# A change to a kernel

A Trainium2 kernel in raw Bass. Each change is traced through the code before it is run; then its result is given, and at the end why.

## The inputs

From the reference program:

~~~python
D_MODEL = 1024
BATCH = 1
SEQ = 512
DEPTH = 2
N_HEADS = 16
N_KV_HEADS = 2
HEAD_DIM = 64
GROUP = N_HEADS // N_KV_HEADS
ROT_DIM = HEAD_DIM // 4
ROPE_THETA = 500000.0
WINDOW = 128
BLOCK = 128
CONV_CH = D_MODEL // 2
CONV_WIDTH = 31
D_FF = -(-(8 * D_MODEL) // (3 * 256)) * 256
EPS = 1e-6
Q_W = N_HEADS * HEAD_DIM
KV_W = N_KV_HEADS * HEAD_DIM
IN_W = Q_W + 2 * KV_W + 2 * CONV_CH + 2 * D_MODEL
SPLITS = tuple(int(s) for s in np.cumsum([Q_W, KV_W, KV_W, CONV_CH, CONV_CH, D_MODEL])[:])
DEPTH_2 = 1
EXPAND = 2
D_MIX = EXPAND * D_MODEL
D_SSD = D_MIX // 2
D_SB = D_MIX - D_SSD
N_SSD_HEADS = D_SSD // HEAD_DIM
N_SB_HEADS = D_SB // HEAD_DIM
SSD_GROUPS = 2
SSD_STATE = 128
CONV_WIDTH_2 = 4
D_CONV = D_SSD + 2 * SSD_GROUPS * SSD_STATE
SSD_CHUNK = 128
SB_BLOCK = 128
D_FF_2 = -(-8 * D_MODEL // (3 * 256)) * 256
N_MOD = 6
IN_SPLITS = [int(s) for s in np.cumsum([D_SSD, D_CONV, N_SSD_HEADS, D_SB, D_SB])]
D_IN_PROJ = IN_SPLITS[-1] + D_SB
def setup_inputs(seed=0):
    out = dict(first_inputs(seed))
    for name, value in second_inputs(seed + 1).items():
        if name != "x":
            out[name + "_2"] = value
    return out
def setup_inputs(seed=0):
    import zlib
    import numpy as np
    out = dict(_drawn_inputs(seed))
    spreads = {}
    factors = {'norm_mix': 4.391,
     'q_norm': 8.0,
     'k_norm': 8.0,
     'sinks': 8.0,
     'conv_b': 2.93,
     'conv_ln_g': 5.027,
     'conv_ln_b': 5.571,
     'norm_ffn': 2.827,
     'b_ada_2': 5.878,
     'norm1_w_2': 8.0,
     'conv_b_2': 64.0,
     'd_skip_2': 200.0,
     'ssd_norm_w_2': 173.07,
     'q_norm_w_2': 80.627,
     'k_norm_w_2': 86.918,
     'norm2_w_2': 22.727}
    for name, (base, spread) in spreads.items():
        noise = np.random.default_rng([zlib.crc32(name.encode()), seed]).standard_normal(out[name].shape)
        drawn = base * np.exp(spread * noise) if base else spread * noise
        out[name] = __import__('jax').numpy.asarray(drawn.astype(out[name].dtype))
    for name, factor in factors.items():
        out[name] = (out[name] * factor).astype(out[name].dtype)
    return out
~~~

## The kernel

This version passes the check below. Parts that the changes do not touch are left out, as marked.

~~~python
import concourse.bass as bass
from concourse import mybir
from contextlib import ExitStack
F32, F32R, BF16, I32 = mybir.dt.float32, mybir.dt.float32r, mybir.dt.bfloat16, mybir.dt.int32
ACT, ALU = mybir.ActivationFunctionType, mybir.AluOpType
AX = mybir.AxisListType
P, T, D = 128, 512, 1024
KT = D // P
BLK = T // P
DEPTH = 2
HD, NH = 64, 16
FT = 22
# ... lines 13 to 15 left out
RW, RR = 4, 2
C_U, C_K, C_Q, C_V, C_GATE, C_CO, C_WO, C_GU, C_DN = 0, 8, 9, 17, 18, 34, 38, 46, 90
C_LAYER = 112
B_DT, B_XBC, B_Z, B_V, B_Q, B_K, B_WO, B_GU, B_DN = 0, 1, 13, 21, 29, 37, 45, 61, 105
# ... lines 20 to 22 left out
    at, out = 0, {}
# ... lines 24 to 29 left out
XT = 12
# ... lines 31 to 36 left out
def build(nc, x_t, stream, ada, params, consts, masks, out_t):
    ctx = ExitStack()
    with ctx:
        def sb(name, shape, dt=F32, on=ctx):
            return on.enter_context(nc.sbuf_tensor(name, shape, dt))
        def stage(name):
            return ctx.enter_context(nc.semaphore(name))
# ... lines 44 to 47 left out
        with ExitStack() as region:
            soft_hi, soft_lo = sb("soft_hi", [P, 2, 1280], F32R, region), sb("soft_lo", [P, 2, 1280], F32R, region)
            weight = sb("weight", [P, 2, 1280], F32, region)
            later_sum, earlier_sum, all_sum = (sb(n, [P, P], F32R, region) for n in ("later_sum", "earlier_sum", "all_sum"))
        hh, hl = sb("hh", [P, KT, T], F32R), sb("hl", [P, KT, T], F32R)
        raw = sb("raw", [P, RR, D])
        wh, wl = sb("wh", [P, RW, D], F32R), sb("wl", [P, RW, D], F32R)
        tmp = sb("tmp", [P, 6, T])
# ... lines 56 to 58 left out
        rstd, root = sb("rstd", [P, T]), sb("root", [P, T])
# ... lines 60 to 63 left out
        eps, q_gain, neg_a, rstd_col = small[:, 0:1], small[:, 1:2], small[:, 2:3], small[:, 3:7]
# ... lines 65 to 88 left out
        with ExitStack() as region:
            xc = sb("xc", [P, XT, T], F32, region)
            xg = sb("xg", [P, BLK, D], F32, region)
            z = sb("z", [P, KT, T], F32, region)
            cb = sb("cb", [P, 2, T], F32, region)
            carried = sb("carried", [P, 3, D], F32, region)
            with ExitStack() as before_heads:
                bn = sb("bn", [P, 2, BLK, P], F32, before_heads)
                xd = sb("xd", [P, D], F32, before_heads)
                pre = sb("pre", [P, 2, T + 3], F32, before_heads)
                dt_t = sb("dt_t", [P, T], F32, before_heads)
                to_end, whole = sb("to_end", [P, BLK, NH], F32, before_heads), sb("whole", [P, BLK, NH], F32, before_heads)
            sb("under_v2", [P, BLK, D], F32, region)
            acs_t = sb("acs_t", [P, T], F32, region)
            dt_acs = sb("dt_acs", [P, 2, BLK, NH], F32, region)
        with ExitStack() as region:
            sh_ = sb("ssd_h", [P, KT, T], F32R, region)
            sp1 = sb("sp1", [P, 2048], F32, region)
            sl_ = sb("ssd_l", [P, KT, T], F32R, region)
            q2, k2 = sb("q2", [P, KT, T], F32, region), sb("k2", [P, KT, T], F32, region)
            v2 = sb("v2", [P, BLK, D], F32, region)
            ls1 = sb("ls1", [P, 1280], F32, region)
        with ExitStack() as region:
            sb("under_oh", [P, 20, T], F32, region)
            oh, ol = sb("oh", [P, KT, T], F32R, region), sb("ol", [P, KT, T], F32R, region)
        bank = ctx.enter_context(nc.psum_tensor("bank", [P, 8, T], F32))
# ... lines 115 to 133 left out
        sq_ready, sq_used = stage("sq_ready"), stage("sq_used")
        root_ready, rstd_ready = stage("root_ready"), stage("rstd_ready")
        hh_ready, hl_ready = stage("hh_ready"), stage("hl_ready")
        x_new = stage("x_new")
        lin_free = stage("lin_free")
# ... lines 139 to 153 left out
        dt_log, neg_a_ready, dt_ready, dt_turned, dt_acs_ready = (stage(n) for n in ("dt_log", "neg_a_ready", "dt_ready", "dt_turned", "dt_acs_ready"))
# ... lines 155 to 157 left out
        run_ready, run_diff, run_exp, diff_exp = (stage(n) for n in ("run_ready", "run_diff", "run_exp", "diff_exp"))
        within_ready, across_ready, y_ready, y_out = (stage(n) for n in ("within_ready", "across_ready", "y_ready", "y_out"))
        y_normed, ssdh_ready, ssdl_ready = (stage(n) for n in ("y_normed", "ssdh_ready", "ssdl_ready"))
        blocks_ready, head_root, head_rstd, qk2_normed, v2_turned, v2_out = (stage(n) for n in ("blocks_ready", "head_root", "head_rstd", "qk2_normed", "v2_turned", "v2_out"))
# ... lines 162 to 167 stand in the diff
        square_sums = stage("square_sums")
        sum_ready = stage("sum_ready")
        down_ready = stage("down_ready")
# ... lines 171 to 186 left out
        ident, ones, swap, halves = cst_of("ident"), cst_of("ones"), cst_of("swap"), cst_of("halves")
        cos, sin = cst_of("cos"), cst_of("sin")
        minus_later, keep = cst_of("later"), cst_of("keep")
        minus_ones, head_blocks = keep, swap
        SQ_MIX, SQ_QK, SQ_LN, SQ_FFN, SQ_LAYER = 0, 8, 17, 21, 29
        M_U, M_K, M_KSPREAD, M_KSWAP, M_V, M_VT, M_GU, M_LAYER = 0, 8, 14, 17, 26, 28, 29, 73
# ... lines 193 to 196 left out
        ROOTS = 5
        KSUM, QSUM = 4, 16
        CB, MB, SB, RB = C_BLOCK2, DEPTH * M_LAYER, DEPTH * SQ_LAYER, ROOTS * DEPTH
        M_DT, M_XBC, M_Z, M_SQ, M_OUT = 0, 1, 13, 21, 37
        S_NORM1, S_SSD, S_HEADS, S_NORM2 = 0, 8, 16, 32
        N1, N2 = 2 * DEPTH, 2 * DEPTH + 1
        XN = 16 * DEPTH
        SSD_EARLY, SSD_STEP = 14, 6
# ... lines 205 to 214 left out
        PAIRS = NH // 2
        def piece(t, p, e):
            return 4 * t + 2 * p + e
        def ssd_blocks(t):
            return range(SSD_EARLY, 22) if t == 0 else range(SSD_STEP * t + 16, SSD_STEP * t + 22)
        def ssd_tile_after(t, i):
            n = ssd_blocks(t)[i] + 1
# ... lines 222 to 229 stand in the diff
        HEAD_FREE = {j: j - 3 if j < 14 else j - 1 for j in range(4, 16)} | {12: 9, 13: 10}
        SSD_BANK = {1: 7}
        MG2 = MB + M_OUT
        END_AT = 2 * BLK * NH
        acc_of = lambda i: bank[:, 4 + i % 3, :]
        half_cols = [slice(0, T // 2), slice(T // 2, T)]
        norm2_root = [bank[:, 5, half_cols[0]], bank[:, 6, half_cols[1]]]
        norm2_sum = [bank[:, 4, half_cols[0]], bank[:, 7, half_cols[1]]]
        norm1_squares = [xc[:, i, :] for i in range(KT)]
# ... lines 239 to 247 left out
        def _(sp):
# ... lines 249 to 253 left out
            for s in range(RR):
                sp.wait_ge(lo_ready, s + 1)
                sp.dma_start(raw[:, s, :], stream[RR + s]).then_inc(raw_in[s], 16)
# ... lines 257 to 259 left out
            with sp.Fori(1, passes) as i:
                for s in range(RR):
                    sp.wait_ge(lo_ready, i * RR + (s + 1))
                    sp.dma_start(raw[:, s, :], stream[bass.ds(i * RR + (s + RR), 1)].rearrange("a p n -> p (a n)")).then_inc(raw_in[s], 16)
            for c in range((passes + 1) * RR, N_CHUNKS):
                sp.wait_ge(lo_ready, c - RR + 1)
                sp.dma_start(raw[:, c % RR, :], stream[c]).then_inc(raw_in[c % RR], 16)
# ... lines 267 to 271 left out
        def _(pool):
            def rest(c, slot, raw_slot):
                pool.wait_ge(hi_ready, c + 1)
                nc.gpsimd.tensor_tensor(wl[:, slot, :], raw[:, raw_slot, :], wh[:, slot, :].bitcast(F32),
                                        ALU.subtract).then_inc(lo_ready, 1)
            def rests(first, end):
                passes = (end - first) // RW
                with pool.Fori(0, passes) as i:
                    for s in range(RW):
                        rest(i * RW + (first + s), (first + s) % RW, (first + s) % RR)
                for c in range(first + passes * RW, end):
                    rest(c, c % RW, c % RR)
# ... lines 284 to 294 left out
            done = 0
            for l in range(DEPTH):
                c0 = l * C_LAYER
                rests(done, c0 + C_U + 2 + RW)
                p = 0
                for i in range(C_U + 2, C_GATE + 16):
                    c = c0 + i
                    rest(c + RW, (c + RW) % RW, (c + RW) % RR)
# ... lines 303 to 305 left out
                        p += 1
                done = c0 + C_GATE + 16 + RW
            q0 = CB + B_Q
# ... lines 309 to 323 stand in the diff
            def join_third(t, e):
                pool.wait_ge(third_ready, 2 * t + e + 1)
                at = log1p[e][:, SB_AT[2] + P:SB_AT[2] + 2 * P]
# ... lines 327 to 352 left out
        def _(act):
            links = [0]
            def link(instruction):
                links[0] += 1
                instruction.then_inc(act_linked, 1)
                act.wait_ge(act_linked, links[0])
            af = nc.scalar.activation
            n_chunks = N_CHUNKS
            def round_chunk(c, wait_used=True):
                if isinstance(c, int) and c >= n_chunks:
                    return
                return round_slot(c, c % RW, c % RR, 16 * (c // RR + 1), wait_used)
# ... lines 365 to 369 left out
            def square(item, src):
                if item >= 2:
                    act.wait_ge(sq_used, item - 1)
                af(tmp[:, item % 2, :], src, ACT.Square).then_inc(sq_ready, 1)
            def root_of(item, dst, src, mean):
                act.wait_ge(sq_used, item)
                af(dst, src, ACT.Sqrt, bias=eps[0:src.shape[0], :], scale=mean).then_inc(root_ready, 1)
            def root_of_sum(n):
                act.wait_ge(sum_ready, n)
                af(root[:, :] if n <= N1 else bank[:, 5, :], bank[:, 4, :], ACT.Sqrt, bias=eps[:, :], scale=1.0 / D).then_inc(root_ready, 1)
            for j in range(4):
                act.dma_start(x[:, 2 * j:2 * j + 2, :], x_t[:, 2 * j:2 * j + 2, :]).then_inc(x_in[j], 16)
            def first_gained(t):
                act.wait_ge(x_in[t // 2], 16)
                af(hh[:, t, :], x[:, t, :], ACT.Copy, scale=par_l(0, "norm_mix", t)).then_inc(hh_ready, 1)
            def mix_square(t):
                af(q[:, t, :] if t else bank[:, 4, :], x[:, t, :], ACT.Square).then_inc(sq_ready, 1)
# ... lines 387 to 402 left out
            for l in range(DEPTH):
                c0, m0, s0 = l * C_LAYER, l * M_LAYER, l * SQ_LAYER
                if l:
                    for t in range(KT):
                        act.wait_ge(x_new, 16 * l - 8 + t + 1)
                        af(hh[:, t, :], x[:, t, :], ACT.Copy, scale=par_l(l, "norm_mix", t)).then_inc(hh_ready, 1)
# ... lines 409 to 414 left out
                def products(i):
                    for p in range(multiplied[0], multiplied[0] + PRODUCTS_AT[i]):
# ... lines 417 to 419 left out
                        if j == 0:
                            af(conv[:, t, :], glu[:, t, 0:T], ACT.Identity, bias=par_l(l, "conv_b", t), scale=w).then_inc(tap_ready, 1)
# ... lines 422 to 463 left out
                def exps(g):
# ... lines 465 to 470 left out
                    for i in range(4):
                        kv, at = i // 2, n * NH + 2 * (2 * j + i % 2) + i // 2
                        af(prob[:, g % 2, i, lo:], bank[:, b + kv, (i % 2) * 2 * P + lo:(i % 2 + 1) * 2 * P], ACT.Exp,
                           bias=neg_max[:, g % 2, i:i + 1], scale=q_scale[:, at:at + 1], accum_out=den[:, g % 2, i:i + 1])
# ... lines 475 to 537 left out
                for t in range(KT):
# ... lines 539 to 542 left out
                    af(hh[:, t, :], x[:, t, :], ACT.Copy, scale=par_l(l, "norm_ffn", t)).then_inc(hh_ready, 1)
# ... lines 544 to 570 left out
            def norm1_gain(t):
                af(norm1_gained[:, t, :], x[:, t, :], ACT.Copy, scale=mod_gain[:, 0, t:t + 1]).then_inc(gained, 1)
            def norm1_root_of(h):
                act.wait_ge(sum_ready, N1 + 1 + h)
                af(norm1_root[h], norm1_sum[h], ACT.Sqrt, bias=eps[:, :], scale=1.0 / D).then_inc(root_ready, 1)
            link(af(touched[:, :], eps[:, :], ACT.Sqrt))
            act.wait_ge(mod_ready, 2)
            for t in range(6):
                act.wait_ge(x_new, XN - 8 + t + 1)
                norm1_square(t, slice(0, T)).then_inc(sq_ready, 1)
# ... lines 581 to 584 left out
            norm1_square(7, half_cols[0]).then_inc(sq_ready, 1)
            norm1_root_of(0)
            for u in range(2 * KT):
# ... lines 588 to 590 left out
                if u == 0:
                    act.wait_ge(x_new, XN)
                    norm1_square(6, half_cols[1])
                    norm1_square(7, half_cols[1]).then_inc(sq_ready, 1)
# ... lines 595 to 600 left out
            af(neg_a[:, :], par_m("a_log"), ACT.Exp).then_inc(neg_a_ready, 1)
            def silu_xc(i):
                act.wait_ge(xc_conv, i + 1)
                af(xc[:, i, :], acc_of(i), ACT.Silu, bias=par_m("conv_b", i)).then_inc(xc_ready, 1)
            for i in range(XT + 1):
                act.wait_ge(used, CB + B_DT + i + 1)
                round_chunk(CB + B_DT + i + RW)
                if i == 3:
                    act.wait_ge(lin_free, MB + M_DT + 1)
                    link(af(acs_t[:, :], dt_t[:, :], ACT.Abs))
                    link(af(acs_t[:, :], acs_t[:, :], ACT.Exp, scale=-1.0))
                    af(acs_t[:, :], acs_t[:, :], ACT.Ln, bias=1.0).then_inc(dt_log, 1)
                if i == 11:
                    act.wait_ge(end_diff, 1)
                    af(whole[:, :, :].rearrange("p a b -> p (a b)"), bank[:, 7, END_AT:END_AT + BLK * NH], ACT.Exp)
                    af(to_end[:, :, :], to_end[:, :, :], ACT.Exp).then_inc(end_exp, 1)
                if i >= 3:
                    silu_xc(i - 3)
            silu_xc(XT - 2)
            silu_xc(XT - 1)
            def exp_within(t):
# ... lines 622 to 634 stand in the diff
                af(z[:, t, :], z[:, t, :], ACT.Silu).then_inc(z_ready, 1)
                if t == 0:
                    for g in range(2):
                        act.wait_ge(bn_turned, g + 1)
                        af(bn[:, g, :, :].rearrange("p a b -> p (a b)"), bank[:, 4 + g, :], ACT.Copy).then_inc(bn_out, 1)
            def copy_v(t):
                act.wait_ge(used, CB + B_V + t + 1)
                if t >= 2:
                    act.wait_ge(v2_turned, t - 1)
                af(v_tmp[t % 2][:, :], bank[:, 6, :], ACT.Copy).then_inc(v2_copied, 1)
                round_chunk(CB + B_V + t + RW)
            def put_v(t):
                act.wait_ge(v2_turned, t + 1)
                for b in range(BLK):
                    last = af(v2[:, b, t * P:t * P + P], bank[:, 7, b * P:b * P + P], ACT.Copy, scale=rstd_col[:, b:b + 1])
# ... lines 650 to 678 stand in the diff
                if t == 3:
                    head_square(0)
            def head_root_of(j):
                act.wait_ge(sq_used, SB + S_HEADS + j + 1)
                af(bank[:, HEAD_BANK[j], :], bank[:, HEAD_BANK[j], :], ACT.Sqrt, bias=eps[:, :], scale=1.0 / HD).then_inc(head_root, 1)
# ... lines 684 to 689 left out
            act.wait_ge(used, CB + B_WO + 1)
# ... lines 691 to 695 left out
            def log_of(t, p):
                for heads in [(0,), (1,)] if p else [(0, 1)]:
                    for e in heads:
                        act.wait_ge(abs_ready, piece(t, p, e) + 1)
                        af(log1p[e][:, part_at[p]], log1p[e][:, part_at[p]], ACT.Exp, scale=-1.0).then_inc(log_exp, 1)
                    for e in heads:
                        act.wait_ge(log_exp, piece(t, p, e) + 1)
                        af(log1p[e][:, part_at[p]], log1p[e][:, part_at[p]], ACT.Ln, bias=1.0).then_inc(log1p_ready, 1)
            def weights(t, p):
                for e in range(2):
                    act.wait_ge(cum_ready, piece(t, p, e) + 1)
                    af(weight[:, e, part_at[p]], logit[e][p], ACT.Exp).then_inc(weight_ready, 1)
            log_of(0, 0)
            for t in range(PAIRS):
# ... lines 710 to 718 left out
                for i in range(len(ssd_blocks(t))):
                    m = ssd_tile_after(t, i)
                    if m is not None:
                        act.wait_ge(used, CB + B_WO + m + 1)
# ... lines 723 to 726 left out
            def gain_of(t):
                af(x_gained[:, t, :], x[:, t, :], ACT.Copy, scale=mod_gain[:, 1, t:t + 1]).then_inc(gained, 1)
            def last_square(h):
                af(tmp[:, (SB + S_NORM2 + KT - 1) % 2, half_cols[h]], x[:, KT - 1, half_cols[h]], ACT.Square).then_inc(sq_ready, 1)
            def norm2_root_of(h):
                act.wait_ge(sum_ready, N2 + 2 + h)
                af(norm2_root[h], norm2_sum[h], ACT.Sqrt, bias=eps[:, :], scale=1.0 / D).then_inc(root_ready, 1)
# ... lines 734 to 738 left out
            act.wait_ge(sq_used, SB + S_NORM2 + KT - 2)
# ... lines 740 to 768 left out
        def _(dve):
# ... lines 770 to 772 left out
            def link(instruction):
                links[0] += 1
                instruction.then_inc(dve_linked, 1)
                dve.wait_ge(dve_linked, links[0])
            def invert(dst, src):
                roots[0] += 1
                dve.wait_ge(root_ready, roots[0])
                nc.vector.reciprocal(dst, src).then_inc(rstd_ready, 1)
                dve.wait_ge(rstd_ready, roots[0])
# ... lines 782 to 796 left out
            for l in range(DEPTH):
# ... lines 798 to 801 left out
                def mix_add(t):
                    item = l * SQ_LAYER + SQ_MIX
# ... lines 804 to 1100 left out
                def add_norm1_square(t):
                    dve.wait_ge(sq_ready, SB + S_NORM1 + t + 1)
# ... lines 1103 to 1131 left out
            def norm1_shifted(u):
                h, t = u // KT, u % KT
                dve.wait_ge(gained, t + 1)
                if t == 0:
                    dve.wait_ge(root_ready, RB + 1 + h)
# ... lines 1137 to 1139 left out
            def norm1_rest(u):
                h, t = u // KT, u % KT
                dve.wait_ge(hh_ready, 8 * N1 + u + 1)
                tt(hl[:, t, half_cols[h]], norm1_shift[u % 4], hh[:, t, half_cols[h]].bitcast(F32), ALU.subtract).then_inc(hl_ready, 1)
# ... lines 1144 to 1152 left out
            dve.wait_ge(used, CB + B_DT + 1)
# ... lines 1154 to 1156 left out
            for i in range(XT):
                s, acc = i % 2, acc_of(i)
                dve.wait_ge(used, CB + B_XBC + i + 1)
                tt(pre[:, s, 3:], bank[:, (MB + M_XBC + i) % 4, :], rstd[:, :], ALU.mult).then_inc(lin_free, 1)
                dve.wait_ge(lin_free, MB + M_XBC + i + 1)
                if i >= 3:
                    dve.wait_ge(xc_ready, i - 2)
                link(ts(acc, pre[:, s, 0:T], par_m("conv_w", 4 * i), None, ALU.mult))
                for j in range(1, 4):
                    last = stt(acc, pre[:, s, j:j + T], par_m("conv_w", 4 * i + j), acc, ALU.mult, ALU.add)
                    if j < 3:
                        link(last)
                last.then_inc(xc_conv, 1)
                if i == 2:
                    dve.wait_ge(dt_log, 1)
                    link(stt(dt_t[:, :], dt_t[:, :], 0.0, acs_t[:, :], ALU.max, ALU.add))
                    dve.wait_ge(neg_a_ready, 1)
                    link(ts(neg_a[:, :], neg_a[:, :], -1.0, None, ALU.mult))
# ... lines 1175 to 1181 stand in the diff
                if i == 8:
                    dve.wait_ge(end_ready, 1)
                    nc.vector.tensor_copy(rstd_col, bank[:, 7, RSTD_AT:RSTD_AT + BLK])
                    tt(to_end[:, :, :].rearrange("p a b -> p (a b)"), bank[:, 7, END_AT:END_AT + BLK * NH], acs_n.rearrange("p a b -> p (a b)"), ALU.subtract).then_inc(end_diff, 1)
            def scaled_z(t):
                dve.wait_ge(used, CB + B_Z + t + 1)
                tt(z[:, t, :], bank[:, (MB + M_Z + t) % 4, :], rstd[:, :], ALU.mult).then_inc(lin_free, 1)
            scaled_z(0)
            for g in range(2):
                dve.wait_ge(cb_ready, g + 1)
                tt(cb[:, g, :].rearrange("p (a b) -> p a b", a=BLK), bank[:, 6, :].rearrange("p (a b) -> p a b", a=BLK) if g == 0 else bank[:, 7, :].rearrange("p (a b) -> p a b", a=BLK),
                                 keep.unsqueeze(1).to_broadcast([P, BLK, P]), ALU.mult).then_inc(cb_out, 1)
            for u in range(8):
# ... lines 1195 to 1198 left out
                tt(xg[:, b, hf * T:hf * T + T].rearrange("p (a b) -> p a b", b=HD),
                                   bank[:, 4 + u % 4, :].rearrange("p (a b) -> p a b", b=HD),
                                   dt_n[:, b, 8 * hf:8 * hf + 8].unsqueeze(2).to_broadcast([P, 8, HD]), ALU.mult).then_inc(xg_ready, 1)
# ... lines 1202 to 1205 left out
            for b in range(3):
# ... lines 1207 to 1212 left out
                if b == 0:
                    nc.vector.tensor_copy(carried[:, 0, :], st).then_inc(state_out, 1)
                else:
                    dve.wait_ge(state_out, b)
                    link(tt(heads_of(carried[:, b, :]), heads_of(carried[:, b - 1, :]), per_head(whole[:, b, :]), ALU.mult))
                    tt(carried[:, b, :], carried[:, b, :], st, ALU.add).then_inc(state_out, 1)
            blocks_of = lambda ap: ap.rearrange("p (a b) -> p a b", a=BLK)
            def run_differences(t):
                dve.wait_ge(run_ready, t + 1)
                if t >= 2:
                    dve.wait_ge(y_ready, t - 1)
                for e in range(2):
                    h, dst = 2 * t + e, within[t % 2][e]
                    link(tt(blocks_of(dst), blocks_of(bank[:, e, :]), acs_n[:, :, h].unsqueeze(2).to_broadcast([P, BLK, P]), ALU.subtract))
                    ts(dst, dst, 0.0, None, ALU.min).then_inc(run_diff, 1)
            def finish_y(t):
                dve.wait_ge(y_ready, t + 1)
                dve.wait_ge(z_ready, t + 1)
                link(stt(xc[:, t, :], xc[:, t, :], par_m("d_skip", t), bank[:, 2 + t % 2, :], ALU.mult, ALU.add))
                tt(z[:, t, :], z[:, t, :], xc[:, t, :], ALU.mult).then_inc(y_out, 1)
# ... lines 1233 to 1237 left out
            dve.wait_ge(cb_out, 2)
            for t in range(KT):
                g = t // 4
                for e in range(2):
                    dve.wait_ge(diff_exp, 2 * t + e + 1)
# ... lines 1243 to 1249 stand in the diff
                    run_differences(t + 1)
                if t == 6:
                    invert(bank[:, 4, :], bank[:, 4, :])
# ... lines 1253 to 1255 left out
            def head_tile(i):
                if i < KT:
                    dve.wait_ge(ssdl_ready, i + 1)
                dve.wait_ge(used, CB + B_Q + i + 1)
                tt(q2[:, i, :] if i < 8 else k2[:, i - 8, :], bank[:, (MB + M_SQ + 1 + i) % 4, :], rstd[:, :], ALU.mult).then_inc(lin_free, 1)
            finish_y(KT - 1)
# ... lines 1262 to 1271 stand in the diff
                dst, gain = (q2[:, i, :], q_gain[:, :]) if i < 8 else (k2[:, i - 8, :], par_m("k_gain"))
                rstd_of = bank[:, HEAD_BANK[i], :]
                dve.wait_ge(head_root, i + 1)
# ... lines 1275 to 1282 left out
            def add_ssd(t):
                dve.wait_ge(used, CB + B_WO + t + 1)
# ... lines 1285 to 1289 left out
            nc.vector.tensor_copy(all_sum[:, :], minus_ones).then_inc(sums_ready, 1)
# ... lines 1291 to 1308 left out
            def heads_out(t):
                dve.wait_ge(oh_ready, t + 1)
                tt(ol[:, t, :], bank[:, 7, :], oh[:, t, :].bitcast(F32), ALU.subtract).then_inc(ol_ready, 1)
# ... lines 1312 to 1339 left out
            for t in range(KT - 1):
                dve.wait_ge(used, CB + B_WO + KT + t + 1)
# ... lines 1342 to 1346 left out
            def shifted(u):
                h, t = u // KT, u % KT
                dve.wait_ge(gained, KT + t + 1)
                if u == KT:
                    dve.wait_ge(root_ready, RB + 6)
# ... lines 1352 to 1354 left out
            def shifted_rest(u):
                h, t = u // KT, u % KT
                dve.wait_ge(hh_ready, 8 * N2 + 8 + u + 1)
                tt(hl[:, t, half_cols[h]], tmp[:, 2 + u % 4, half_cols[h]], hh[:, t, half_cols[h]].bitcast(F32), ALU.subtract).then_inc(hl_ready, 1)
            dve.wait_ge(half_ready, 1)
            last_x(0, (KT - 1) % 4).then_inc(x_half, 1)
            dve.wait_ge(root_ready, RB + 5)
# ... lines 1362 to 1365 left out
            dve.wait_ge(used, CB + B_WO + 2 * KT)
# ... lines 1367 to 1395 left out
        def _(pe):
            mm = nc.tensor.matmul
# ... lines 1398 to 1408 left out
            def sum_squares(item, dst, weights, start, stop):
                pe.wait_ge(sq_ready, item + 1)
                mm(dst, weights, tmp[:, item % 2, :], start=start, stop=stop).then_inc(sq_used, 1)
# ... lines 1412 to 1448 left out
            for l in range(DEPTH):
# ... lines 1450 to 1517 left out
                def scores(g):
# ... lines 1519 to 1532 left out
                    for i in range(2):
                        c = i * 2 * P
                        for kv in range(2):
                            half = slice(HD * kv, HD * kv + HD)
# ... lines 1537 to 1559 left out
                for g in range(16):
# ... lines 1561 to 1599 left out
                    for w in range(1 if n == 0 else 0, 2):
                        for kv in range(2):
                            half = slice(HD * kv, HD * kv + HD)
# ... lines 1603 to 1628 left out
                pe.wait_ge(root_ready, ROOTS * l + 5)
# ... lines 1630 to 1668 left out
            def norm1_sums(h):
                if h == 0:
                    pe.wait_ge(square_sums, 5)
                mm(norm1_sum[h], ones, norm1_squares[0][:, half_cols[h]], start=True, stop=False).then_inc(sq_used, 4)
                pe.wait_ge(sq_ready, SB + S_NORM1 + KT - 1 + h)
                mm(norm1_sum[h], ones, norm1_squares[6][:, half_cols[h]], start=False, stop=False)
                mm(norm1_sum[h], ones, norm1_squares[7][:, half_cols[h]], start=False, stop=True).then_inc(sum_ready, 1)
# ... lines 1676 to 1683 left out
            for u in range(2 * KT):
# ... lines 1685 to 1688 left out
                for i in range(2):
                    if u == 0:
                        pe.wait_ge(lo_ready, CB + i + 1)
# ... lines 1692 to 1695 left out
            for i in range(2, XT + 1):
                if i == 7:
                    pe.wait_ge(dt_ready, 1)
# ... lines 1699 to 1710 left out
            def turn_xs(u):
# ... lines 1712 to 1714 left out
                for i in range(4):
                    last = turn(bank[:, 4 + u % 4, i * P:i * P + P], xc[:, 4 * hf + i, b * P:b * P + P], ident)
                last.then_inc(xs_turned, 1)
            def states(b):
                pe.wait_ge(xd_ready, b + 1)
                if b >= 2:
                    pe.wait_ge(state_out, b - 1)
                if b == 0:
                    pe.wait_ge(xg_ready, 8)
# ... lines 1724 to 1739 stand in the diff
                    pe.wait_ge(xc_ready, XT)
                    for g in range(2):
                        for b in range(BLK):
                            last = turn(bank[:, 4 + g, b * P:b * P + P], xc[:, 8 + g, b * P:b * P + P], ident)
                        last.then_inc(bn_turned, 1)
                    pe.wait_ge(end_exp, 1)
                    for g in range(2):
                        for b in range(BLK):
                            at = slice(b * P, b * P + P)
                            last = mm(bank[:, 6 + g, at], xc[:, 8 + g, at], xc[:, 10 + g, at], start=True, stop=True)
# ... lines 1750 to 1755 left out
                if t == 3:
                    for u in range(4, 8):
                        turn_xs(u)
# ... lines 1759 to 1766 stand in the diff
                    pe.wait_ge(v2_out, t)
                for b in range(BLK):
                    last = turn(bank[:, 7, b * P:b * P + P], v_tmp[t % 2][:, b * P:b * P + P], ident)
                last.then_inc(v2_turned, 1)
            def half_v(h):
                t = h // 2
                c = CB + B_V + t
# ... lines 1774 to 1783 left out
            halves_of = [slice(0, HD), slice(HD, P)]
            for t in range(KT):
                half_v(2 * t)
                if t + 1 < KT:
# ... lines 1788 to 1793 stand in the diff
                    pe.wait_ge(lin_free, MB + M_SQ)
                if t >= 2:
                    pe.wait_ge(y_out, t - 1)
                pe.wait_ge(within_ready, 2 * t + 2)
                for b in range(BLK):
                    at = slice(b * P, b * P + P)
                    for e, half in enumerate(halves_of):
                        mm(bank[half, 2 + t % 2, at], xg[:, b, t * P + e * HD:t * P + e * HD + HD], within[t % 2][e][:, at],
                           start=b == 0, stop=b == 0, skip_group_check=True)
                pe.wait_ge(across_ready, 2 * t + 2)
# ... lines 1804 to 1814 stand in the diff
                if i >= 4:
                    pe.wait_ge(qk2_normed, HEAD_FREE[i])
# ... lines 1817 to 1835 stand in the diff
                    pe.wait_ge(lin_free, MB + M_SQ + i - 3)
                c = CB + B_Q + i
                tile(c, c % RW, (MB + M_SQ + 1 + i) % 4, hh, hl, between(i))
            def ssd_block(n):
                t, kk = n // KT, n % KT
                c = CB + B_WO + t
# ... lines 1842 to 1844 left out
                        pe.wait_ge(ssd_added, t if t > 2 else 1)
                    else:
                        pe.wait_ge(ssdl_ready, KT)
                        pe.wait_ge(qk2_normed, 11 + t)
# ... lines 1849 to 1858 stand in the diff
                    pe.wait_ge(qk2_normed, 16)
                    pe.wait_ge(lin_free, MB + M_OUT)
                else:
                    pe.wait_ge(weight_ready, piece(t - 1, p, 1) + 1)
                for j in part_keys[p]:
                    n = T - j * P
                    for e, half in enumerate(halves_of):
                        at = SB_BANK[e][j]
                        mm(flat[:, at:at + n], k2[half, t, j * P:j * P + P], q2[half, t, j * P:T], start=j != 3, stop=False, skip_group_check=True)
# ... lines 1868 to 1872 left out
            def later_sums(t, p, e):
# ... lines 1874 to 1893 left out
                sums(soft_lo[:, e, :]).then_inc(cum_ready, 1)
# ... lines 1895 to 1942 left out
            def norm2_squares(h):
                if h == 0:
                    pe.wait_ge(sq_used, SB + S_NORM2 + KT - 1)
                mm(norm2_sum[h], ones, root[:, half_cols[h]], start=True, stop=False)
                pe.wait_ge(sq_ready, SB + S_NORM2 + KT + h)
                mm(norm2_sum[h], ones, tmp[:, (SB + S_NORM2 + KT - 1) % 2, half_cols[h]], start=False, stop=True).then_inc(sum_ready, 1)
# ... lines 1949 to 2001 left out
        at = np.cumsum([0, NH * HD, P, P, CT * P, CT * P, D, D])
# ... lines 2003 to 2014 left out
    at = np.cumsum([0, D, XT * P, NH, D, D, D])
# ... lines 2016 to 2075 left out
~~~

## The check

Each version is built for the chip and then run in the instruction-level simulator with its race detector on. The run must end, and the outputs must be finite and agree with the reference within bounds. A version can fail by a data race, a semaphore race, a deadlock, NaN or inf, wrong values, a read of memory that it has not written, or a refusal by the build. The simulator fills memory that was never written with NaN and refuses most reads of bytes that still belong to an earlier tile. The race detector takes semaphore waits and drains, with what follows from them, as order. Queue order serves between TensorE's matmuls and transposes, except in the row-tile case below; on another engine it does not order a compute instruction's write after an earlier compute instruction's read, whatever the distance. It also counts as data races, when nothing orders them, two engines on one PSUM bank and 32-partition quadrant, reads included; two matmuls from different row tiles of one tiling mode into one bank and quadrant; and two Pool instructions in which different Q7 cores both read or both write the same 16 partitions, the cores being counted from each operand's start partition. A wait on an engine's compute instruction covers its earlier compute instructions. Most reads of SBUF or PSUM bytes last written under another tensor's name are refused, padding included.

## Change 1, to the kernel above

~~~diff
--- before.py
+++ after.py
@@ -162,6 +162,7 @@
         logit_ready, abs_ready, log_exp, log1p_ready, soft_ready, cum_ready, weight_ready, o_ready, oh_ready, ol_ready = (
             stage(n) for n in ("logit_ready", "abs_ready", "log_exp", "log1p_ready", "soft_ready", "cum_ready", "weight_ready", "o_ready", "oh_ready", "ol_ready"))
         tap_ready, tap_added = stage("tap_ready"), stage("tap_added")
+        y_summed, square_split = stage("y_summed"), stage("square_split")
         mean_out, var_out, gated = stage("mean_out"), stage("var_out"), stage("gated")
         co_ready, co_out = stage("co_ready"), stage("co_out")
         conv_summed, ln_summed = stage("conv_summed"), stage("ln_summed")
@@ -222,8 +223,12 @@
             return n // KT - 1 if n % KT == 0 else None
         v_tmp = [root, ls1[:, 640:640 + T]]
         within = [[tmp[:, 2, :], tmp[:, 3, :]], [cos, sin]]
-        across = [tmp[:, 4, :], tmp[:, 5, :]]
-        SQUARES_IN = {0: {}, 1: {}, 2: {5: 0}, 3: {2: 1, 5: 2}} | {i: {5: i - 1} for i in range(4, 16)}
+        across = [[tmp[:, 4, :], tmp[:, 5, :]], [weight[:, 1, 0:T], weight[:, 1, T:2 * T]]]
+        y_squares = [weight[:, 0, 0:T], weight[:, 0, T:2 * T]]
+        running_split, pick, block_sum = soft_lo[:, 0, 0:T], earlier_sum[:, 0:NH], all_sum
+        square_hi = [soft_hi[:, 0, i * T:i * T + T] for i in range(2)]
+        square_lo = [soft_lo[:, 1, i * T:i * T + T] for i in range(2)]
+        SQUARES_IN = {0: {}, 1: {}, 2: {6: 0}, 3: {3: 1, 6: 2}} | {i: {6: i - 1} for i in range(4, 16)}
         ROOTS_AT = {0: [], 1: [], 2: [0], 3: [1, 2]} | {i: [i - 1] for i in range(4, 16)}
         NORMS_AT = {0: [], 1: [], 2: [0, 1]} | {i: [i - 1] for i in range(3, 16)}
         HEAD_BANK = [4 + j % 4 if j < 12 else 4 + j % 2 for j in range(16)]
@@ -309,15 +314,32 @@
             def ssd_rest(t):
                 pool.wait_ge(ssdh_ready, t + 1)
                 nc.gpsimd.tensor_tensor(sl_[:, t, :], z[:, t, :], sh_[:, t, :].bitcast(F32), ALU.subtract).then_inc(ssdl_ready, 1)
-            rests(done, q0 + RW)
-            ssd_rest(0)
-            ssd_rest(1)
-            for i in range(KT - 2):
+            def add_y_square(t):
+                item = SB + S_SSD + t
+                pool.wait_ge(sq_ready, item + 1)
+                if t % 4 > 1:
+                    pool.wait_ge(sq_used, item)
+                nc.gpsimd.tensor_tensor(y_squares[t // 4], y_squares[t // 4], tmp[:, item % 2, :], ALU.add).then_inc(sq_used, 2 if t % 4 == 1 else 1)
+            def square_rest(i):
+                item = SB + S_HEADS + i
+                pool.wait_ge(sq_ready, item + 1)
+                nc.gpsimd.tensor_tensor(square_lo[i % 2], tmp[:, item % 2, :], square_hi[i % 2].bitcast(F32), ALU.subtract).then_inc(square_split, 1)
+            rests(done, CB + B_V + RW)
+            for t in range(KT):
+                c = CB + B_V + t + RW
+                rest(c, c % RW, c % RR)
+                if t % 4:
+                    add_y_square(t)
+            for t in range(4):
+                ssd_rest(t)
+            for i in range(16):
+                square_rest(i)
                 c = q0 + RW + i
                 rest(c, c % RW, c % RR)
-                ssd_rest(i + 2)
+                if i + 4 < KT:
+                    ssd_rest(i + 4)
             pairs_from = CB + B_WO + 1 + RW
-            rests(q0 + RW + KT - 2, pairs_from)
+            rest(q0 + RW + 16, (q0 + RW + 16) % RW, (q0 + RW + 16) % RR)
             def soft_rest(t, p, e):
                 pool.wait_ge(soft_ready, piece(t, p, e) + 1)
                 nc.gpsimd.tensor_tensor(soft_lo[:, e, part_at[p]], soft[e][:, part_at[p]], soft_hi[:, e, part_at[p]].bitcast(F32), ALU.subtract).then_inc(soft_split, 1)
@@ -622,13 +644,22 @@
                 for e in range(2):
                     act.wait_ge(run_diff, 2 * t + e + 1)
                     af(within[t % 2][e], within[t % 2][e], ACT.Exp).then_inc(diff_exp, 1)
-            def exp_across():
+            def exp_across(t):
+                act.wait_ge(run_diff, 2 * t + 2)
                 for e in range(2):
-                    af(across[e], bank[:, e, :], ACT.Exp).then_inc(run_exp, 1)
+                    af(bank[:, e, :], bank[:, e, :], ACT.Exp).then_inc(run_exp, 1)
+            def y_square(t):
+                item = SB + S_SSD + t
+                act.wait_ge(y_out, t + 1)
+                act.wait_ge(sq_used, item - 1)
+                af(y_squares[t // 4] if t % 4 == 0 else tmp[:, item % 2, :], z[:, t, :], ACT.Square).then_inc(sq_ready, 1)
+            def y_root(g):
+                act.wait_ge(y_summed, g + 1)
+                af(bank[:, 4 + g, :], bank[:, 4 + g, :], ACT.Sqrt, bias=eps[:, :], scale=1.0 / (D // 2)).then_inc(root_ready, 1)
             for t in range(KT):
                 if t == KT - 1:
                     exp_within(0)
-                    exp_across()
+                    exp_across(0)
                 act.wait_ge(used, CB + B_Z + t + 1)
                 round_chunk(CB + B_Z + t + RW)
                 act.wait_ge(lin_free, MB + M_Z + t + 1)
@@ -650,29 +681,29 @@
                 last.then_inc(v2_out, 1)
             for t in range(1, KT):
                 exp_within(t)
+                exp_across(t)
                 if t != 6:
                     copy_v(t - 1)
-                act.wait_ge(y_ready, t)
-                exp_across()
                 if t == 6:
-                    root_of(SB + S_SSD + 4, bank[:, 4, :], bank[:, 4, :], 1.0 / (D // 2))
+                    y_root(0)
                 if t == 1:
                     act.wait_ge(state_out, 3)
                 put_v(t - 1)
-                act.wait_ge(y_out, t)
-                square(SB + S_SSD + t - 1, z[:, t - 1, :])
+                y_square(t - 1)
                 if t == 5:
                     copy_v(5)
             copy_v(KT - 1)
-            act.wait_ge(y_out, KT)
-            square(SB + S_SSD + KT - 1, z[:, KT - 1, :])
+            y_square(KT - 1)
             put_v(KT - 1)
-            root_of(SB + S_SSD + 8, bank[:, 5, :], bank[:, 5, :], 1.0 / (D // 2))
+            y_root(1)
             def head_square(i):
+                item, src = SB + S_HEADS + i, q2[:, i, :] if i < 8 else k2[:, i - 8, :]
+                act.wait_ge(lin_free, MB + M_SQ + i + 1)
+                act.wait_ge(sq_used, item - 1)
+                af(square_hi[i % 2], src, ACT.Square)
+                af(tmp[:, item % 2, :], src, ACT.Square).then_inc(sq_ready, 1)
                 act.wait_ge(used, CB + B_Q + i + 1)
                 round_chunk(CB + B_Q + i + RW)
-                act.wait_ge(lin_free, MB + M_SQ + i + 1)
-                square(SB + S_HEADS + i, q2[:, i, :] if i < 8 else k2[:, i - 8, :])
             for t in range(KT):
                 act.wait_ge(y_normed, t + 1)
                 af(sh_[:, t, :], z[:, t, :], ACT.Copy).then_inc(ssdh_ready, 1)
@@ -1175,7 +1206,10 @@
                     link(ts(tmp[:, 2, :], dt_t[:, :], neg_a[:, :], None, ALU.mult))
                     for b in range(BLK):
                         last = nc.vector.tensor_tensor_scan(acs_t[:, b * P:b * P + P], ones, tmp[:, 2, b * P:b * P + P], 0.0, ALU.mult, ALU.add)
-                    last.then_inc(dt_ready, 1)
+                    link(last)
+                    tt(pick, ident[:, 0:NH], ident[:, HD:HD + NH], ALU.add)
+                    link(nc.vector.tensor_copy(running_split, acs_t[:, :]))
+                    tt(running_split[HD:P, :], acs_t[HD:P, :], running_split[HD:P, :].bitcast(F32), ALU.subtract).then_inc(dt_ready, 1)
                 if i == 5:
                     dve.wait_ge(dt_turned, 1)
                     nc.vector.tensor_copy(dt_acs[:, :, :, :].rearrange("p a b c -> p (a b c)"), bank[:, 7, 0:2 * BLK * NH]).then_inc(dt_acs_ready, 1)
@@ -1243,7 +1277,7 @@
                     tt(within[t % 2][e], within[t % 2][e], cb[:, g, :], ALU.mult).then_inc(within_ready, 1)
                 for e in range(2):
                     dve.wait_ge(run_exp, 2 * t + e + 1)
-                    tt(across[e], across[e], xc[:, 10 + g, :], ALU.mult).then_inc(across_ready, 1)
+                    tt(across[t % 2][e], bank[:, e, :], xc[:, 10 + g, :], ALU.mult).then_inc(across_ready, 1)
                 if t:
                     finish_y(t - 1)
                 if t + 1 < KT:
@@ -1262,10 +1296,11 @@
             nc.vector.memset(minus_ones, -1.0)
             link(nc.vector.memset(head_blocks, 0.0))
             link(nc.vector.memset(head_blocks[0:HD, 0:HD], 1.0))
-            nc.vector.memset(head_blocks[HD:P, HD:P], 1.0).then_inc(blocks_ready, 1)
-            invert(bank[:, 5, :], bank[:, 5, :])
+            link(nc.vector.memset(head_blocks[HD:P, HD:P], 1.0))
+            nc.vector.tensor_copy(block_sum[:, :], head_blocks).then_inc(blocks_ready, 1)
             dve.wait_ge(lin_free, MB + M_SQ)
             head_tile(0)
+            invert(bank[:, 5, :], bank[:, 5, :])
             for t in range(4, KT):
                 normed_y(t)
             def norm_head(i):
@@ -1724,16 +1759,14 @@
                 for g in range(2):
                     last = mm(bank[:, 4 + 2 * (b % 2) + g, :], bn[:, g, b, :], xd[:, g * T:g * T + T], start=True, stop=True)
                 last.then_inc(state_ready, 1)
-            head_rows = [slice(0, NH), slice(HD, HD + NH)]
             def running(t):
                 if t == 0:
                     pe.wait_ge(lin_free, MB + M_SQ - 1)
                 else:
-                    pe.wait_ge(run_diff, 2 * t)
-                    pe.wait_ge(run_exp, 2 * t)
-                for e, rows in enumerate(head_rows):
-                    at = rows.start + 2 * t + e
-                    last = mm(bank[:, e, :], ident[rows, at:at + 1].to_broadcast([NH, P]), acs_t[rows, :], start=True, stop=True)
+                    pe.wait_ge(across_ready, 2 * t)
+                for e in range(2):
+                    h = 2 * t + e
+                    last = mm(bank[:, e, :], pick[:, h:h + 1].to_broadcast([P, P]), running_split, start=True, stop=True)
                 last.then_inc(run_ready, 1)
             for t in range(KT):
                 if t == 1:
@@ -1759,8 +1792,9 @@
                 if t in (4, 5, 6):
                     states(t - 4)
                 lin(CB + B_Z + t, MB + M_Z + t, (lambda kk: running(0) if kk == 2 else None) if t == KT - 1 else lambda kk: None)
-            def sum_y(t):
-                sum_squares(SB + S_SSD + t, bank[:, 4 + t // 4, :], ones, t % 4 == 0, t % 4 == 3)
+            def sum_y(g):
+                pe.wait_ge(sq_used, SB + S_SSD + 4 * g + 4)
+                mm(bank[:, 4 + g, :], ones, y_squares[g], start=True, stop=True).then_inc(y_summed, 1)
             def turn_v(t):
                 pe.wait_ge(v2_copied, t + 1)
                 if t:
@@ -1788,6 +1822,8 @@
                     running(t + 1)
                 if t:
                     turn_v(t - 1)
+                if t == 5:
+                    sum_y(0)
                 half_v(2 * t + 1)
                 if t == 0:
                     pe.wait_ge(state_out, 3)
@@ -1804,11 +1840,9 @@
                 for b in range(1, BLK):
                     at = slice(b * P, b * P + P)
                     for e, half in enumerate(halves_of):
-                        last = mm(bank[half, 2 + t % 2, at], carried[:, b - 1, t * P + e * HD:t * P + e * HD + HD], across[e][:, at],
+                        last = mm(bank[half, 2 + t % 2, at], carried[:, b - 1, t * P + e * HD:t * P + e * HD + HD], across[t % 2][e][:, at],
                                   start=False, stop=True, skip_group_check=True)
                 last.then_inc(y_ready, 1)
-                if t:
-                    sum_y(t - 1)
             def head_squares(i):
                 if i == 0:
                     pe.wait_ge(blocks_ready, 1)
@@ -1817,19 +1851,20 @@
                 else:
                     pe.wait_ge(y_normed, KT)
                     pe.wait_ge(v2_out, KT)
-                sum_squares(SB + S_HEADS + i, bank[:, HEAD_BANK[i], :], head_blocks, True, True)
+                pe.wait_ge(square_split, i + 1)
+                mm(bank[:, HEAD_BANK[i], :], block_sum[:, :], square_hi[i % 2], start=True, stop=False)
+                mm(bank[:, HEAD_BANK[i], :], block_sum[:, :], square_lo[i % 2], start=False, stop=True).then_inc(sq_used, 1)
             def between(i):
                 def put(kk):
-                    if i == 0 and kk == 6:
-                        sum_y(KT - 1)
+                    if i == 0 and kk == 7:
                         turn_v(KT - 1)
+                        sum_y(1)
                     if kk in SQUARES_IN[i]:
                         head_squares(SQUARES_IN[i][kk])
                 return put
             for i in range(16):
                 if i == 0:
-                    pe.wait_ge(run_diff, NH)
-                    pe.wait_ge(run_exp, NH)
+                    pe.wait_ge(across_ready, NH)
                 if i in (2, 3):
                     pe.wait_ge(y_out, KT - 3 + i)
                 if i >= 4:
@@ -1849,10 +1884,10 @@
                 last = three(bank[:, SSD_BANK.get(t, 6), :], c % RW, kk, sh_[:, kk, :], sl_[:, kk, :], kk == 0, kk == KT - 1)
                 if kk == KT - 1:
                     last.then_inc(used, 1)
-            for n in range(4):
+            for n in range(6):
                 ssd_block(n)
             head_squares(15)
-            for n in range(4, SSD_EARLY):
+            for n in range(6, SSD_EARLY):
                 ssd_block(n)
             def logits(t, p):
                 if t == 0:
~~~

### Trace

**1. The diff, hunk by hunk.**
- Semaphores `y_summed` and `square_split` are added.
- New views: `across[1]` and `y_squares` in `weight`, `running_split` and `square_lo` in `soft_lo`, `square_hi` in `soft_hi`, `pick` in `earlier_sum`, `block_sum` in `all_sum`. `SQUARES_IN` moves one kk later.
- Pool gains `add_y_square` and `square_rest`, and its `rest`/`ssd_rest` order changes.
- ACT: `exp_across(t)` works in place in banks 0 and 1; `y_square`, `y_root` and a two-output `head_square` are new.
- DVE: at i == 2, `pick` and `running_split` are written before `dt_ready`. The across product reads PSUM. `block_sum` is written, and the second `invert` moves after `head_tile(0)`.
- PE: `running` uses 128 rows, `sum_y` takes one matmul per group, `head_squares` takes two matmuls, and the `ssd_block` split becomes 6.

**2. Pool chunk counts.** The old code covered chunks up to `pairs_from = CB+B_WO+1+RW`, which is CB+50. The new code has `rests(done, CB+B_V+RW)` up to CB+25, eight more up to CB+33 (= `q0+RW`), sixteen up to CB+49, then one more, `q0+RW+16` = CB+49. The end is CB+50, so the counts agree. `ssd_rest` runs for 0..3, then 4..7 at i = 0..3, which is eight in all.

**3. Semaphore `sq_used` for the y squares.** Take B = SB+8.
- t=0 writes `y_squares[0]` directly.
- t=1: ACT waits B, and Pool adds 2, giving B+2.
- t=2: ACT waits B+1, Pool waits B+2, giving B+3.
- t=3: ACT waits B+2, Pool waits B+3, giving B+4. `sum_y(0)` waits for B+4.
- t=4: ACT waits B+3. t=5: ACT waits B+4, and Pool gives B+6.
- t=7 gives B+8, which `sum_y(1)` waits for. `head_square(0)` has item B+8 and waits B+7.

Does any tmp slot get reused too early? t=3 reuses the slot of t=1 and waits B+2, which only the add of t=1 supplies. The count closes.

**4. Banks 0 and 1 in `running`.** ACT writes exp in place after `run_diff` 2t+2, DVE reads after `run_exp`, and PE rewrites after `across_ready` 2t. On one bank and quadrant, PE, DVE and ACT follow each other through these waits. Is ACT's bank 0 exp beside DVE's read of bank 0? DVE's read waits `run_exp` 2t+1, while ACT goes on to bank 1. These are different banks, so there is no conflict.

**5. Operand legality of `pick`.** `ident[:, 0:NH] + ident[:, HD:HD+NH]` gives column h a one at rows h and 64+h. `running_split` holds a rounded copy at rows 0..63. Rows 64..127 hold the remainder, provided `acs_t` rows 64+ mirror rows 0+. The old `head_rows` read heads at both 0 and 64, which supports the mirroring. The arithmetic is plausible.

**6. Where do the new views lie?** `soft_hi`, `soft_lo`, `weight` and the three sum matrices are opened in `with ExitStack() as region:`. That region closes before the next line, `hh, hl = sb("hh", [P, KT, T], F32R), sb("hl", ...)`. The allocation is therefore released and `hh` begins at the same byte.

Do the other regions follow this reading? `xc` takes 12×2048 = 24576 bytes and `xg` 16384, so `z` is at 40960. In the next region `sh_` 16384 + `sp1` 8192 + `sl_` 16384 = 40960, so `q2` lies over `z`. The wait `dve.wait_ge(ssdl_ready, i + 1)` before `q2[:, i, :]` guards exactly that. `under_oh` is 20×2048 = 40960 too. Regions overlay what follows them.

**7. Bytes, from the start of the region.**
- `soft_hi` 0..10240, `soft_lo` 10240..20480, `weight` 20480..30720.
- `later_sum` ..31232, `earlier_sum` ..31744, `all_sum` ..32256.
- `hh` 0..16384 and `hl` 16384..32768.

So `running_split` (10240..12288) is `hh[:, 5, :]`. `pick` (31232..31296) is in `hl[:, 7, :]`, which spans 30720..32768. `y_squares` begins at 20480 in `hl[:, 2, :]`. `square_hi` covers `hh` tiles 0 and 1. `block_sum` is in `hl[:, 7, :]`.

**8. Are `hh` and `hl` dead by then?** They hold the norm1 output for the second block. `norm1_rest` writes `hl[:, t, half_cols[h]]` before B_DT. The Q/K loop still has `tile(c, c % RW, (MB + M_SQ + 1 + i) % 4, hh, hl, between(i))` for i = 0..15. In the old code the softmax buffers had their first printed write, `nc.vector.tensor_copy(all_sum[:, :], minus_ones)`, after the head work. The contents are live for the XBC, Z, V, Q and K tiles.

**9. First bad write, run by hand.** DVE at i=2 has waited `used` for XBC tile 2, then `dt_log`, which ACT gives only after Abs, Exp and Ln. It then issues `tt(pick, ...)`, the copy into `running_split` and the subtraction. Meanwhile PE goes on to XBC tile 3 and beyond. The bank ring is four deep, and DVE has already freed the banks of tiles 0 to 2. PE's printed `dt_ready` wait comes only at i == 7. The body of those tiles is left out, but they are linear tiles of the same normalised input.

Does any wait order PE's reads of `hl[:, 7, :]` and `hh[:, 5, :]` for tile 3 against the DVE write? The last `used` value DVE took is tile 2's, and no printed line makes DVE wait for tile 3. Nor does PE wait for DVE's write before i == 7. The pair is unordered in both directions.

**10. What follows if the run went on.** PE reads under the name `hl` or `hh` bytes last written as `earlier_sum` or `soft_lo`, which the simulator refuses. The projections would also be wrong. `y_squares`, `across[1]`, `square_hi`, `square_lo` and `block_sum` repeat the fault against the V, Q and K tiles.

**11. Remaining places.** `head_squares` needs `square_split` i+1, and `square_hi[i%2]` is rewritten after `sq_used` item-1, which PE's second matmul gives. These close on their own terms. `y_root(0)` at t=6 waits `y_summed` 1, which PE gives at t=5 once Pool has added t=3, so no cycle shows.

**12. Weighing.** The overlay of the new views on live `hh`/`hl` is certain on every schedule. The first meeting is DVE's write of `pick` and `running_split` against PE's reads in the following XBC tiles, with nothing between them. ACT's three activations delay that write, so PE has probably already read those bytes for tile 3, and an unordered access would be reported first. The refusal of stale-named bytes is the near alternative. The forecast is a data race.

Verdict before the run: it fails with a data race (chance of passing: 4 in 100).

### Result

The version read memory that it had not written, or went out of bounds.

~~~text
RuntimeError: Attempt to read data for sbuf tensor hh (id: 16) accessed memory that's potentially conflicting with
  - soft_lo (line 41, 
~~~

## Trying a fix

Steps 6 to 10 found this overlay: the refused read is of `hh` (id 16), over bytes written as `soft_lo` (line 41, where the message is cut). `running_split` is the first such write. Every new view in that region needs bytes outside live `hh` and `hl`.

~~~diff
--- before.py
+++ after.py
@@ -100,8 +100,16 @@
                 to_end, whole = sb("to_end", [P, BLK, NH], F32, before_heads), sb("whole", [P, BLK, NH], F32, before_heads)
             sb("under_v2", [P, BLK, D], F32, region)
+            with ExitStack() as over_acs:
+                run_split = sb("run_split", [P, T], F32R, over_acs)
             acs_t = sb("acs_t", [P, T], F32, region)
             dt_acs = sb("dt_acs", [P, 2, BLK, NH], F32, region)
+            sb("under_v_tmp", [P, T], F32, region)
+            with ExitStack() as before_blocks:
+                pick_heads = sb("pick_heads", [P, NH], F32R, before_blocks)
+            block_sum = sb("block_sum", [P, P], F32R, region)
         with ExitStack() as region:
             sh_ = sb("ssd_h", [P, KT, T], F32R, region)
+            with ExitStack() as before_logs:
+                hi_pair, lo_pair = sb("hi_pair", [P, 2, T], F32R, before_logs), sb("lo_pair", [P, 2, T], F32R, before_logs)
             sp1 = sb("sp1", [P, 2048], F32, region)
             sl_ = sb("ssd_l", [P, KT, T], F32R, region)
@@ -224,9 +232,10 @@
         v_tmp = [root, ls1[:, 640:640 + T]]
         within = [[tmp[:, 2, :], tmp[:, 3, :]], [cos, sin]]
-        across = [[tmp[:, 4, :], tmp[:, 5, :]], [weight[:, 1, 0:T], weight[:, 1, T:2 * T]]]
-        y_squares = [weight[:, 0, 0:T], weight[:, 0, T:2 * T]]
-        running_split, pick, block_sum = soft_lo[:, 0, 0:T], earlier_sum[:, 0:NH], all_sum
-        square_hi = [soft_hi[:, 0, i * T:i * T + T] for i in range(2)]
-        square_lo = [soft_lo[:, 1, i * T:i * T + T] for i in range(2)]
+        in_blocks = lambda ap: ap.rearrange("p (a b) -> p a b", a=BLK)
+        across = [[in_blocks(tmp[:, 4, :]), in_blocks(tmp[:, 5, :])], [in_blocks(xc[:, 8, :]), v2[:, :, D - P:D]]]
+        y_squares = [xc[:, 9, :], xc[:, 9, :]]
+        running_split, pick = run_split[:, :], pick_heads[:, :]
+        square_hi = [hi_pair[:, i, :] for i in range(2)]
+        square_lo = [lo_pair[:, i, :] for i in range(2)]
         SQUARES_IN = {0: {}, 1: {}, 2: {6: 0}, 3: {3: 1, 6: 2}} | {i: {6: i - 1} for i in range(4, 16)}
         ROOTS_AT = {0: [], 1: [], 2: [0], 3: [1, 2]} | {i: [i - 1] for i in range(4, 16)}
@@ -652,4 +661,6 @@
                 item = SB + S_SSD + t
                 act.wait_ge(y_out, t + 1)
+                if t == 4:
+                    act.wait_ge(y_summed, 1)
                 act.wait_ge(sq_used, item - 1)
                 af(y_squares[t // 4] if t % 4 == 0 else tmp[:, item % 2, :], z[:, t, :], ACT.Square).then_inc(sq_ready, 1)
@@ -1207,8 +1218,5 @@
                     for b in range(BLK):
                         last = nc.vector.tensor_tensor_scan(acs_t[:, b * P:b * P + P], ones, tmp[:, 2, b * P:b * P + P], 0.0, ALU.mult, ALU.add)
-                    link(last)
-                    tt(pick, ident[:, 0:NH], ident[:, HD:HD + NH], ALU.add)
-                    link(nc.vector.tensor_copy(running_split, acs_t[:, :]))
-                    tt(running_split[HD:P, :], acs_t[HD:P, :], running_split[HD:P, :].bitcast(F32), ALU.subtract).then_inc(dt_ready, 1)
+                    last.then_inc(dt_ready, 1)
                 if i == 5:
                     dve.wait_ge(dt_turned, 1)
@@ -1218,4 +1226,8 @@
                     nc.vector.tensor_copy(rstd_col, bank[:, 7, RSTD_AT:RSTD_AT + BLK])
                     tt(to_end[:, :, :].rearrange("p a b -> p (a b)"), bank[:, 7, END_AT:END_AT + BLK * NH], acs_n.rearrange("p a b -> p (a b)"), ALU.subtract).then_inc(end_diff, 1)
+                    tt(pick, ident[:, 0:NH], ident[:, HD:HD + NH], ALU.add)
+                    link(nc.vector.tensor_copy(tmp[:, 2, :], acs_t[:, :]))
+                    link(nc.vector.tensor_copy(running_split, tmp[:, 2, :]))
+                    link(tt(running_split[HD:P, :], tmp[HD:P, 2, :], running_split[HD:P, :].bitcast(F32), ALU.subtract))
             def scaled_z(t):
                 dve.wait_ge(used, CB + B_Z + t + 1)
@@ -1278,5 +1290,5 @@
                 for e in range(2):
                     dve.wait_ge(run_exp, 2 * t + e + 1)
-                    tt(across[t % 2][e], bank[:, e, :], xc[:, 10 + g, :], ALU.mult).then_inc(across_ready, 1)
+                    tt(across[t % 2][e], in_blocks(bank[:, e, :]), in_blocks(xc[:, 10 + g, :]), ALU.mult).then_inc(across_ready, 1)
                 if t:
                     finish_y(t - 1)
@@ -1841,5 +1853,5 @@
                     at = slice(b * P, b * P + P)
                     for e, half in enumerate(halves_of):
-                        last = mm(bank[half, 2 + t % 2, at], carried[:, b - 1, t * P + e * HD:t * P + e * HD + HD], across[t % 2][e][:, at],
+                        last = mm(bank[half, 2 + t % 2, at], carried[:, b - 1, t * P + e * HD:t * P + e * HD + HD], across[t % 2][e][:, b, :],
                                   start=False, stop=True, skip_group_check=True)
                 last.then_inc(y_ready, 1)
~~~

No new view touches `hh` or `hl` now. `xc` tiles 8 and 9 are free after the states, the last `v2` columns until `put_v(7)`, `sp1` bytes until the logits. The shared square sum is held by `y_summed`, and the split follows `end_ready`. The region still ends at byte 95232. Risks are a left-out reader of `acs_t`, `sp1` or the tail of `ls1`, and a second fault in the change's own ordering or accuracy. Chance of passing: 66 in 100.

The patched version passed the check.

The pass confirms that the new places for the views hold in the simulator; the patched version was not run on a chip. It cures the overlay and keeps both `across` pairs. The two groups now share one square tile, so `act.wait_ge(y_summed, 1)` gives up the overlap of the second group's first square with the first group's sum. No run tested a hunk alone; that left-out lines leave the chosen bytes alone was assumed.

## Why change 1 failed

The check's rule decides: most reads of bytes last written under another tensor's name are refused. What protected these lines before was time: the first printed write to the softmax buffers follows the Q/K tiles, the last use of this `hh` and `hl`. Past PE's `dt_ready` wait at `i == 7` the foreign write is ordered first. A chip would be harmed too: the projections would multiply decay sums in place of normalised input (not run).

The trace in hindsight. Steps 6 to 8 reached the cause, and step 10 named the reported refusal. The ranking in step 12 failed. Step 12 says "an unordered access would be reported first", resting on the guess that "PE has probably already read those bytes for tile 3". That guess was not tested against later tiles, although step 9 itself notes that PE waits `dt_ready` at `i == 7`. From there the write is ordered before PE's reads, so a later read under the old name meets foreign bytes on every schedule that gets that far. Step 12 calls the overlay certain but ranks the possible race above it.

Step 10's further overlays, `y_squares`, `across[1]`, `square_hi`, `square_lo` and `block_sum`, all have other bytes in the patched version, and so does `pick`. The race claimed before `i == 7` was neither confirmed nor excluded by the failing run.

To carry over. When a change borrows a view of a buffer from a closed allocation region, add up its bytes against the tensors opened after it and find their last read. If a later wait puts such a read after the foreign write, rank the stale-name refusal above a race whose report rests on a guess about which reads came first.
